# A change to a kernel

A Trainium2 kernel in Tile for eight cores. Each change is traced through the code before it is run; then its result is given, and at the end why.

## The inputs

From the reference program:

~~~python
D_MODEL = 1024
BATCH = 1
SEQ = 2048
DEPTH = 2
CHUNK = 64
PLE_DIM = 256
N_A = DEPTH // 2
N_B = DEPTH - N_A
POOL_WINDOWS = (2, 4, 8, 16)
N_POOL_GROUPS = len(POOL_WINDOWS)
POOL_GROUP_DIM = D_MODEL // N_POOL_GROUPS
POOL_WMAX = max(POOL_WINDOWS)
SB_HEADS = 16
SB_HEAD_DIM = D_MODEL // SB_HEADS
SB_SCALE = SB_HEAD_DIM ** -0.5
Q_BLOCK = 128
EPS = 1e-6
kernel_name = "yoco_pool_stickbreaking_hybrid"
_drawn_inputs = setup_float32
def setup_float32(seed: int = 0) -> dict:
    key = jax.random.key(0)
    ks = jax.random.split(key, 20)
    D, C = D_MODEL, POOL_GROUP_DIM
    f32 = jnp.float32
    def nrm(k, shape, fan_in, gain=1.0):
        return jax.random.normal(k, shape, f32) * (gain * fan_in ** -0.5)
    def gain(k, shape):
        return 1.0 + 0.05 * jax.random.normal(k, shape, f32)
    return {
        "x": jax.random.normal(ks[0], (BATCH, SEQ, D), f32),
        "p": jax.random.normal(ks[1], (DEPTH, BATCH, SEQ, PLE_DIM), f32),
        "a_norm": gain(ks[2], (N_A, D)),
        "a_w_in": nrm(ks[3], (N_A, D, 2 * D), D),
        "a_w_group": nrm(ks[4], (N_A, N_POOL_GROUPS, C, C), C),
        "a_scale": gain(ks[5], (N_A, D)),
        "a_w_out": nrm(ks[6], (N_A, D, D), D, 0.5),
        "kv_norm": gain(ks[7], (D,)),
        "w_kv": nrm(ks[8], (D, 2 * D), D),
        "k_norm": gain(ks[9], (SB_HEAD_DIM,)),
        "b_norm": gain(ks[10], (N_B, D)),
        "b_w_in": nrm(ks[11], (N_B, D, 2 * D), D),
        "b_q_norm": gain(ks[12], (N_B, SB_HEAD_DIM)),
        "b_w_out": nrm(ks[13], (N_B, D, D), D, 0.5),
        "ple_w": nrm(ks[14], (DEPTH, PLE_DIM, D), PLE_DIM, 0.5),
        "ple_gate_w": nrm(ks[15], (DEPTH, D, D), D),
    }
def setup_float32(seed=0):
    import zlib
    import numpy as np
    out = dict(_drawn_inputs(seed))
    spreads = {}
    factors = {'a_norm': 3.169,
     'a_scale': 4.426,
     'kv_norm': 6.002,
     'k_norm': 8.0,
     'b_norm': 5.954,
     'b_q_norm': 8.0}
    for name, (base, spread) in spreads.items():
        noise = np.random.default_rng([zlib.crc32(name.encode()), seed]).standard_normal(out[name].shape)
        drawn = base * np.exp(spread * noise) if base else spread * noise
        out[name] = __import__('jax').numpy.asarray(drawn.astype(out[name].dtype))
    for name, factor in factors.items():
        out[name] = (out[name] * factor).astype(out[name].dtype)
    return out
def setup_inputs():
    return {k: jnp.asarray(v).astype(jnp.bfloat16) for k, v in setup_float32(0).items()}
~~~

## The kernel

This version passes the check below.

~~~python
import numpy as np
import ml_dtypes
import concourse.bass as bass
import concourse.tile as tile
from concourse import mybir
from contextlib import ExitStack
F32 = mybir.dt.float32
BF16 = mybir.dt.bfloat16
F16 = mybir.dt.float16
I32 = mybir.dt.int32
ACT = mybir.ActivationFunctionType
ALU = mybir.AluOpType
AX = mybir.AxisListType
PSUM = bass.MemoryType.PSUM
D = 1024
KT = 8
EPS = 1e-6
NC = 8
GROUPS = [list(range(8))]
WINDOWS = (2, 4, 8, 16)
def input_shard_spec() -> dict[str, tuple]:
    return {}
def _band_tables():
    t = np.arange(128)[None, :]
    s = np.arange(128)[:, None]
    k = np.arange(16)[:, None]
    th = np.arange(16)[None, :]
    def one(first):
        main = np.zeros((128, 4, 128), np.float32)
        halo = np.zeros((32, 4, 16), np.float32)
        out = np.zeros((128, 704), np.float32)
        for g, w in enumerate(WINDOWS):
            cnt = np.minimum(t + 1, w) if first else np.full_like(t, w)
            main[:, g] = np.where((s <= t) & (s > t - w), 1.0 / cnt, 0.0) - (s == t)
            if not first:
                halo[16:, g] = np.where(k - 16 > th - w, 1.0 / w, 0.0)
        out[:, 0:512] = main.reshape(128, 512)
        out[:, 512:640] = np.eye(128)
        out[:32, 640:704] = halo.reshape(32, 64)
        return out
    return np.concatenate([one(c == 0) for c in range(NC)], axis=0)
def _const_table():
    ident = np.eye(128, dtype=np.float32)
    flip = ident[::-1].copy()
    p = np.arange(128)[:, None]
    c = np.arange(128)[None, :]
    mask = np.where(c <= p, -1e30, 0.0)
    bf = np.concatenate([ident, mask], axis=1).astype(ml_dtypes.bfloat16).view(np.uint16)
    hf = np.concatenate([ident, flip], axis=1).astype(np.float16).view(np.uint16)
    return np.concatenate([bf, hf], axis=1).view(ml_dtypes.bfloat16)
def kernel(tc: tile.TileContext, ins: dict, outs: list) -> None:
    nc = tc.nc
    out = outs[0]
    bands_d = nc.inline_tensor(_band_tables().astype(np.float16), name="bands")
    const_d = nc.inline_tensor(_const_table(), name="consts")
    pid = nc.sync.partition_id()
    outer, stage_a = ExitStack(), ExitStack()
    def pool(es, name, bufs, **kw):
        return es.enter_context(tc.tile_pool(name=name, bufs=bufs, **kw))
    cp = pool(outer, "const", 1)
    kp = pool(outer, "keep", 1)
    sp = pool(outer, "small", 2)
    b1p = pool(outer, "b1", 2)
    bk = pool(outer, "b1keep", 1)
    psB = pool(outer, "psB", 2, space=PSUM)
    wa = pool(stage_a, "wA", 1)
    aa = pool(stage_a, "actA", 1)
    psA = pool(stage_a, "psA", 3, space=PSUM)
    consts = cp.tile([128, 512], BF16, name="consts_sb")
    nc.scalar.dma_start(out=consts[:], in_=const_d[:, :])
    ident, mask = consts[:, 0:128], consts[:, 128:256]
    ident16, flip16 = consts[:, 256:384].bitcast(F16), consts[:, 384:512].bitcast(F16)
    band_sb = [cp.tile([128, 704], F16, name=f"band{h}") for h in range(2)]
    grow = cp.tile([32, 128], BF16, name="grow")
    hrow = cp.tile([2, 128], BF16, name="hrow")
    for n, src in enumerate([ins["a_norm"][0, :], ins["a_scale"][0, :], ins["b_norm"][0, :], ins["kv_norm"][:]]):
        nc.scalar.dma_start(out=grow[8 * n:8 * n + 8, :], in_=src.rearrange("(kt p) -> kt p", p=128))
    x_sb = [aa.tile([128, D], BF16, name=f"x{h}") for h in range(2)]
    xh_sb = [aa.tile([128, D], BF16, name=f"xo{h}", tag=f"sg{h}") for h in range(2)]
    warm = cp.tile([128, 1], F32, name="warm")
    nc.vector.memset(warm[:], 0.0)
    nc.scalar.activation(warm[:], warm[:], ACT.Sigmoid)
    for h in range(2):
        for q in range(1, 4):
            nc.gpsimd.memset(xh_sb[h][32 * q:32 * q + 32, :], 0.0)
    def load_x(h):
        nc.sync.dma_start(out=x_sb[h][:], in_=ins["x"][0, bass.ds(pid * 128 + 1024 * h, 128), :])
        prev = (pid + 15) % 16
        lo = prev * 128 + 96 if h == 0 else pid * 128 + 992
        nc.sync.dma_start(out=xh_sb[h][0:32, :], in_=ins["x"][0, bass.ds(lo, 32), :])
    def load_w(p_, src, cols, name, splits=1, after=None):
        w = p_.tile([128, src.shape[0] // 128, cols], BF16, tag=name, name=name)
        v = src.rearrange("(kt p) n -> p kt n", p=128)
        step = cols // splits
        for s in range(splits):
            ld = nc.sync.dma_start(out=w[:, :, s * step:(s + 1) * step], in_=v[:, :, s * step:(s + 1) * step])
            if after is not None:
                tc.add_manual_dep(ld.ins, after.ins.name,
                                  mybir.DependencyInfo(mybir.DependencyClass.Sync, mybir.DependencyReason.DATA),
                                  reason="load behind the exchange")
        return w
    load_x(0)
    nc.sync.dma_start(out=band_sb[0][:], in_=bands_d[bass.ds(pid * 128, 128), :])
    w_in = wa.tile([128, KT, 2048], BF16, name="w_in")
    w_in_v = ins["a_w_in"][0].rearrange("(kt p) n -> p kt n", p=128)
    for s in range(4):
        nc.sync.dma_start(out=w_in[:, :, s * 512:(s + 1) * 512], in_=w_in_v[:, :, s * 512:(s + 1) * 512])
        if s == 0:
            load_x(1)
            nc.sync.dma_start(out=band_sb[1][:], in_=bands_d[128:256, :])
    w_grp = wa.tile([128, 4, 2, 256], BF16, name="w_grp")
    nc.sync.dma_start(out=w_grp[:], in_=ins["a_w_group"][0].rearrange("g (ct p) d -> p g ct d", p=128))
    w_out = load_w(wa, ins["a_w_out"][0], D, "w_out", 2)
    p_sb = []
    for h in range(2):
        pt = aa.tile([128, 256], BF16, name=f"p0{h}")
        nc.sync.dma_start(out=pt[:], in_=ins["p"][0, 0, bass.ds(pid * 128 + 1024 * h, 128), :])
        p_sb.append(pt)
    for n, src in enumerate([ins["k_norm"].rearrange("(o h p) -> o h p", o=1, h=1),
                             ins["b_q_norm"].rearrange("o (h p) -> o h p", h=1)]):
        nc.sync.dma_start(out=hrow[n:n + 1, :].rearrange("o (h p) -> o h p", h=2), in_=src.to_broadcast([1, 2, 64]))
    ple0 = load_w(wa, ins["ple_w"][0], D, "ple0")
    gate0 = load_w(wa, ins["ple_gate_w"][0], D, "gate0", 2)
    w4r = bk.tile([128, KT, 512], BF16, name="w4r", tag="kv")
    w4 = kp.tile([128, KT, 512], F16, name="w4")
    for n, (src, off) in enumerate([
        (ins["b_w_in"][0], 0), (ins["w_kv"], 0), (ins["w_kv"], 1024), (ins["b_w_in"][0], 1024),
    ]):
        v = src.rearrange("(kt p) n -> p kt n", p=128)
        nc.sync.dma_start(out=w4r[:, :, n * 128:(n + 1) * 128], in_=v[:, :, bass.ds(pid * 128 + off, 128)])
    ple1 = load_w(kp, ins["ple_w"][1], D, "ple1")
    p1_sb = []
    for h in range(2):
        pt = kp.tile([128, 256], BF16, name=f"p1{h}")
        nc.sync.dma_start(out=pt[:], in_=ins["p"][1, 0, bass.ds(pid * 128 + 1024 * h, 128), :])
        p1_sb.append(pt)
    zeros = cp.tile([128, 1], F32, name="zeros")
    nc.gpsimd.memset(zeros[:], 0.0)
    gps0 = psA.tile([128, 1024], BF16, tag="d0", name="gT")
    nc.tensor.transpose(gps0[:, 0:32], grow[:], ident[0:32, 0:32])
    gains = cp.tile([128, 32], F32, name="gains")
    nc.vector.tensor_copy(gains[:], gps0[:, 0:32])
    a_norm, a_scale = gains[:, 0:8], gains[:, 8:16]
    def rsqrt(ss, n, inv, tag):
        v = sp.tile([128, n], F32, name="rs_v", tag=f"{tag}v")
        nc.vector.tensor_scalar(v[:], ss, inv, EPS, op0=ALU.mult, op1=ALU.add)
        y = sp.tile([128, n], I32, name="rs_y", tag=f"{tag}y")
        nc.vector.tensor_scalar(y[:], v[:].bitcast(I32), -0.5, float(0x5F3759DF), op0=ALU.mult, op1=ALU.add)
        yf = y[:].bitcast(F32)
        t = sp.tile([128, n], F32, name="rs_t", tag=f"{tag}t")
        for _ in range(2):
            nc.vector.scalar_tensor_tensor(t[:], yf, -0.5, v[:], op0=ALU.mult, op1=ALU.mult)
            nc.vector.tensor_tensor(t[:], t[:], yf, op=ALU.mult)
            nc.vector.scalar_tensor_tensor(yf, t[:], 1.5, yf, op0=ALU.add, op1=ALU.mult)
        return yf
    def transposes(src, perm, dst_ps, n=KT):
        for kt in range(n):
            nc.tensor.transpose(dst_ps[:, kt * 128:(kt + 1) * 128], src[:, kt * 128:(kt + 1) * 128], perm)
    class Stream:
        def __init__(self, act, ps, sfx):
            self.act, self.ps, self.sfx = act, ps, sfx
            self.n = 0
        def sb(self, shape, dtype, tag, name=None):
            self.n += 1
            return self.act.tile(shape, dtype, tag=f"{tag}{self.sfx}", name=f"{name or tag}{self.sfx}_{self.n}")
        def d(self, dtype=F32):
            self.n += 1
            return self.ps.tile([128, 512 if dtype == F32 else 1024], dtype, tag=f"d{self.sfx}",
                                name=f"d{self.sfx}_{self.n}")
    def gate_stage(S, xa, pt, ple, gate, res, ev=None, add=None):
        xab = S.sb([128, D], BF16, "xab")
        nc.scalar.copy(xab[:], xa[:])
        tps = S.d(BF16)
        transposes(xab, ident, tps)
        xaT = S.sb([128, KT, 128], BF16, "pooT")
        if ev is None:
            nc.vector.tensor_copy(xaT[:].rearrange("p a b -> p (a b)"), tps[:])
        else:
            nc.scalar.copy(xaT[:].rearrange("p a b -> p (a b)"), tps[:])
        pps = S.d(BF16)
        transposes(pt, ident, pps, 2)
        pT = S.sb([128, 2, 128], BF16, "pT")
        nc.scalar.copy(pT[:].rearrange("p a b -> p (a b)"), pps[:, 0:256])
        for n in range(2):
            sl = slice(n * 512, (n + 1) * 512)
            gps = S.d()
            for kt in range(KT):
                nc.tensor.matmul(gps[:], lhsT=xaT[:, kt, :], rhs=gate[:, kt, sl], start=kt == 0, stop=kt == KT - 1)
            sg = S.sb([128, 512], F32, "sg")
            nc.scalar.activation(sg[:], gps[:], ACT.Sigmoid)
            lps = S.d()
            for kt in range(2):
                nc.tensor.matmul(lps[:], lhsT=pT[:, kt, :], rhs=ple[:, kt, sl], start=kt == 0, stop=kt == 1)
            nc.vector.tensor_tensor(sg[:], lps[:], sg[:], op=ALU.mult)
            (add or nc.vector).tensor_tensor(res[:, sl], xa[:, sl], sg[:], op=ALU.add)
    def phase_a(h, S):
        stat = cp.tile([128, 2], F32, name=f"statA{h}")
        nc.vector.memset(stat[:], 1.0)
        junk = S.sb([128, D], BF16, "xab")
        junk2 = S.sb([128, D], BF16, "hn")
        nc.vector.tensor_tensor_reduce(junk[:], x_sb[h][:], x_sb[h][:], 1.0, 0.0, ALU.mult, ALU.add, stat[:, 0:1])
        nc.scalar.activation(junk2[0:32, :], xh_sb[h][0:32, :], ACT.Square, accum_out=stat[0:32, 1:2])
        rA = rsqrt(stat[:], 2, 1.0 / D, f"rA{h}")
        bs = S.sb([128, 704], F16, "xs")
        nc.vector.tensor_scalar(bs[:, 0:640], band_sb[h][:, 0:640], rA[:, 0:1], None, op0=ALU.mult)
        nc.vector.tensor_scalar(bs[:, 640:704], band_sb[h][:, 640:704], rA[:, 1:2], None, op0=ALU.mult)
        hpT = S.sb([128, KT, 512], F16, "hpT")
        for kt in range(KT):
            ps = S.d()
            nc.tensor.matmul(ps[:], lhsT=x_sb[h][:, kt * 128:(kt + 1) * 128], rhs=bs[:, 0:512],
                             start=True, stop=False, skip_group_check=True)
            nc.tensor.matmul(ps[:].rearrange("p (g t) -> p g t", g=4)[:, :, 0:16],
                             lhsT=xh_sb[h][:, kt * 128:(kt + 1) * 128],
                             rhs=bs[:, 640:704].rearrange("p (g t) -> p g t", g=4),
                             start=False, stop=True, skip_group_check=True)
            if kt % 2:
                nc.scalar.activation(hpT[:, kt, :], ps[:], ACT.Copy, scale=a_norm[:, kt:kt + 1])
            else:
                nc.vector.tensor_scalar(hpT[:, kt, :], ps[:], a_norm[:, kt:kt + 1], None, op0=ALU.mult)
        hT = S.sb([128, KT, 128], F16, "hT")
        for q in range(2):
            tps = S.d()
            for kt in range(4 * q, 4 * q + 4):
                nc.tensor.matmul(tps[:, (kt % 4) * 128:(kt % 4) * 128 + 128], lhsT=x_sb[h][:, kt * 128:(kt + 1) * 128],
                                 rhs=bs[:, 512:640], start=True, stop=True)
            nc.vector.tensor_tensor(hT[:, 4 * q:4 * q + 4, :], tps[:].rearrange("p (a b) -> p a b", a=4),
                                    a_norm[:, 4 * q:4 * q + 4].unsqueeze(2).to_broadcast([128, 4, 128]), op=ALU.mult)
        pooT = S.sb([128, KT, 128], F16, "pooT")
        for half in range(2):
            ps = S.d()
            for c in range(4):
                ct = half * 4 + c
                for kt in range(KT):
                    nc.tensor.matmul(ps[:, c * 128:(c + 1) * 128], lhsT=w_in[:, kt, ct * 128:(ct + 1) * 128],
                                     rhs=hpT[:, kt, (ct // 2) * 128:(ct // 2 + 1) * 128],
                                     start=kt == 0, stop=kt == KT - 1)
            nc.scalar.copy(pooT[:, half * 4:half * 4 + 4, :].rearrange("p a b -> p (a b)"), ps[:])
        zs = S.sb([128, KT, 128], F16, "zs")
        for half in range(2):
            ps = S.d()
            for c in range(4):
                ct = half * 4 + c
                for kt in range(KT):
                    nc.tensor.matmul(ps[:, c * 128:(c + 1) * 128],
                                     lhsT=w_in[:, kt, 1024 + ct * 128:1024 + (ct + 1) * 128],
                                     rhs=hT[:, kt, :], start=kt == 0, stop=kt == KT - 1)
            zsl = zs[:, half * 4:half * 4 + 4, :]
            nc.scalar.activation(zsl.rearrange("p a b -> p (a b)"), ps[:], ACT.Sigmoid)
            for c in range(4):
                ct = half * 4 + c
                nc.vector.scalar_tensor_tensor(zs[:, ct, :], ps[:, c * 128:(c + 1) * 128],
                                               a_scale[:, ct:ct + 1], zs[:, ct, :], op0=ALU.mult, op1=ALU.mult)
        yT = S.sb([128, KT, 128], F16, "hT")
        for half in range(2):
            ps = S.d()
            for c in range(4):
                dt_ = half * 4 + c
                g, dd = dt_ // 2, dt_ % 2
                for ct in range(2):
                    nc.tensor.matmul(ps[:, c * 128:(c + 1) * 128], lhsT=w_grp[:, g, ct, dd * 128:(dd + 1) * 128],
                                     rhs=pooT[:, 2 * g + ct, :], start=ct == 0, stop=ct == 1)
            nc.vector.tensor_tensor(yT[:, half * 4:half * 4 + 4, :].rearrange("p a b -> p (a b)"), ps[:],
                                    zs[:, half * 4:half * 4 + 4, :].rearrange("p a b -> p (a b)"), op=ALU.mult)
        xa = S.sb([128, D], F32, "xa")
        for n in range(2):
            ps = S.d()
            for kt in range(KT):
                nc.tensor.matmul(ps[:], lhsT=yT[:, kt, :], rhs=w_out[:, kt, n * 512:(n + 1) * 512],
                                 start=kt == 0, stop=kt == KT - 1)
            nc.vector.tensor_tensor(xa[:, n * 512:(n + 1) * 512], ps[:], x_sb[h][:, n * 512:(n + 1) * 512], op=ALU.add)
        x1 = kp.tile([128, D], F32, name=f"x1{h}")
        gate_stage(S, xa, p_sb[h], ple0, gate0, x1)
        return x1
    def phase_a_tail(h, S, x1):
        st = sp.tile([128, 1], F32, name=f"st{h}", tag=f"st{h}")
        junk = S.sb([128, D], BF16, "xab")
        nc.scalar.activation(junk[:], x1[:], ACT.Square, accum_out=st[:])
        r1 = rsqrt(st[:], 1, 1.0 / D, f"r1{h}")
        xn = S.sb([128, D], F16, "hn")
        nc.vector.tensor_scalar(xn[:], x1[:], r1[:, 0:1], None, op0=ALU.mult)
        tps = S.d(F16)
        transposes(xn, flip16, tps)
        xs = kp.tile([128, D], F16, name=f"xs{h}")
        nc.scalar.copy(xs[:], tps[:])
        return xs
    def exchange(dst, src, pattern, kind):
        with tc.collective(replica_groups=GROUPS, shared_outs=[dst], sems=1) as cc:
            (recv,) = cc.sems
            inc = cc.remote_dma_broadcast_einops(dst, src, remote_sem=recv, **{kind: pattern})
            cc.wait_inc(recv, inc, acquire=[dst], expected_ns=6500)
    for n in range(4):
        for kt in range(KT):
            gi = 16 if n in (0, 3) else 24
            nc.gpsimd.tensor_scalar(w4[:, kt, n * 128:(n + 1) * 128], w4r[:, kt, n * 128:(n + 1) * 128],
                                    gains[:, gi + kt:gi + kt + 1], 1.0, op0=ALU.mult, op1=ALU.mult)
    kv = bk.tile([128, 2, 16, 128], F16, name="kv", tag="kv")
    kT, vv = kv[:, 0], kv[:, 1]
    qp = bk.tile([128, 16, 2, 128], F16, name="qp")
    zz = bk.tile([128, 16, 128], F16, name="zz")
    qkn = [bk.tile([128, 2, 3, 128], F16, name=f"qkn{n}") for n in range(2)]
    for n in range(2):
        nc.gpsimd.memset(qkn[n][:], 0.0)
    xall = [kp.tile([128, 8, D], F16, name="xall0", tag="xall0"), None]
    x1s = [None, None]
    def rsqrt_ops(ss, n, inv, tag):
        v = sp.tile([128, n], F32, name="rs_v", tag=f"{tag}v")
        y = sp.tile([128, n], I32, name="rs_y", tag=f"{tag}y")
        t = sp.tile([128, n], F32, name="rs_t", tag=f"{tag}t")
        yf = y[:].bitcast(F32)
        ops = [
            lambda: nc.vector.tensor_scalar(v[:], ss, inv, EPS, op0=ALU.mult, op1=ALU.add),
            lambda: nc.vector.tensor_scalar(y[:], v[:].bitcast(I32), -0.5, float(0x5F3759DF), op0=ALU.mult, op1=ALU.add),
        ]
        for _ in range(2):
            ops += [
                lambda: nc.vector.scalar_tensor_tensor(t[:], yf, -0.5, v[:], op0=ALU.mult, op1=ALU.mult),
                lambda: nc.vector.tensor_tensor(t[:], t[:], yf, op=ALU.mult),
                lambda: nc.vector.scalar_tensor_tensor(yf, t[:], 1.5, yf, op0=ALU.add, op1=ALU.mult),
            ]
        return ops, yf
    class B1:
        def __init__(self, g):
            self.g = g
            self.raw = b1p.tile([128, 2, 256], F32, name=f"raw{g}", tag="raw")
            self.sq = b1p.tile([128, 2, 256], F32, name=f"sq{g}", tag="sq")
            self.ps, self.sgz = [None, None], [None, None]
        def mm(self, a, part):
            i = 2 * self.g + a
            if part == 0:
                self.ps[a] = psB.tile([128, 512], F32, tag="d", name=f"b{self.g}{a}")
            for kt in range(4 * part, 4 * part + 4):
                self.last = nc.tensor.matmul(self.ps[a][:], lhsT=xall[i // 8][:, i % 8, kt * 128:(kt + 1) * 128],
                                             rhs=w4[:, kt, :], start=kt == 0, stop=kt == KT - 1)
        def evac(self, a):
            ps, i = self.ps[a], 2 * self.g + a
            nc.scalar.copy(self.raw[:, a, :], ps[:, 0:256])
            nc.scalar.activation(self.sq[:, a, :], ps[:, 0:256], ACT.Square)
            nc.scalar.copy(vv[:, 15 - i, :], ps[:, 256:384])
            self.sgz[a] = b1p.tile([128, 128], F32, name=f"sgz{i}", tag="sgz")
            nc.scalar.activation(self.sgz[a][:], ps[:, 384:512], ACT.Sigmoid)
        def silu(self, a):
            nc.vector.tensor_tensor(zz[:, 15 - 2 * self.g - a, :], self.ps[a][:, 384:512], self.sgz[a][:], op=ALU.mult)
        def chain(self):
            ssum = sp.tile([128, 8], F32, name=f"ssum{self.g}", tag="ssum")
            ops, rr = rsqrt_ops(ssum[:], 8, 1.0 / 64, "rq")
            self.rr = rr.rearrange("p (a g) -> p a g", a=2)
            return [lambda: nc.vector.tensor_reduce(ssum[:], self.sq[:].rearrange("p a (g d) -> p (a g) d", d=64),
                                                    axis=AX.X, op=ALU.add)] + ops
        def norm(self, eng):
            qk = qkn[self.g % 2]
            for a in range(2):
                flat = qk[:, a].rearrange("p b c -> p (b c)")
                eng.tensor_tensor(
                    flat.rearrange("p (g d) -> p g d", d=64)[:, 0:4:3, :],
                    self.raw[:, a, 0:128].rearrange("p (g d) -> p g d", d=64),
                    self.rr[:, a, 0:2].unsqueeze(2).to_broadcast([128, 2, 64]), op=ALU.mult)
                eng.tensor_tensor(
                    qk[:, a, 2, :].rearrange("p (g d) -> p g d", d=64),
                    self.raw[:, a, 128:256].rearrange("p (g d) -> p g d", d=64),
                    self.rr[:, a, 2:4].unsqueeze(2).to_broadcast([128, 2, 64]), op=ALU.mult)
        def transpose(self):
            self.tps = psB.tile([128, 1024], F16, tag="d", name=f"bt{self.g}")
            for a in range(2):
                for w in range(3):
                    nc.tensor.transpose(self.tps[:, (a * 4 + w) * 128:(a * 4 + w + 1) * 128],
                                        qkn[self.g % 2][:, a, w, :], ident16)
        def place(self):
            t4 = self.tps[:].rearrange("p (a w t) -> p a w t", a=2, w=4)
            for a in range(2):
                slot = 15 - 2 * self.g - a
                nc.scalar.copy(qp[:, slot], t4[:, a, 0:2, :])
                self.placed = nc.scalar.activation(kT[:, slot, :], t4[:, a, 2, :], ACT.Copy, scale=gqk[:])
        def project_now(self):
            for a in range(2):
                self.mm(a, 0)
                self.mm(a, 1)
                self.evac(a)
                self.silu(a)
            for op in self.chain():
                op()
            self.norm(nc.vector)
    S0, S1 = Stream(aa, psA, "0"), Stream(aa, psA, "1")
    x1s[0] = phase_a(0, S0)
    xs0 = phase_a_tail(0, S0, x1s[0])
    hps = psB.tile([128, 1024], BF16, tag="d", name="hT_")
    nc.tensor.transpose(hps[:, 0:2], hrow[:], ident[0:2, 0:2])
    hg = cp.tile([128, 2], F32, name="hg")
    nc.vector.tensor_copy(hg[:], hps[:, 0:2])
    gqk = cp.tile([128, 1], F32, name="gqk")
    nc.vector.tensor_tensor(gqk[:], hg[:, 0:1], hg[:, 1:2], op=ALU.mult)
    exchange(xall[0][:], xs0[:], "R p f -> S p R f", "repeat")
    x1s[1] = phase_a(1, S1)
    b1s = [B1(0)]
    b1s[0].project_now()
    with tc.issue_after(b1s[0].last.ins):
        xs1 = phase_a_tail(1, S1, x1s[1])
    stage_a.close()
    rt = dict(reuse_waits="tile")
    bp = pool(outer, "B", 1, **rt)
    pP = pool(outer, "attP", 4, **rt)
    pa = pool(outer, "att", 4, **rt)
    fp = pool(outer, "fin", 1, **rt)
    psT = pool(outer, "psT", 2, space=PSUM, **rt)
    psO = pool(outer, "psO", 1, space=PSUM, **rt)
    psL = pool(outer, "psL", 3, space=PSUM, **rt)
    xall[1] = bp.tile([128, 8, D], F16, name="xall1", tag="xall1")
    exchange(xall[1][:], xs1[:], "R p f -> S p R f", "repeat")
    ysends = [bp.tile([128, 8, 128], F16, name=f"ys{h}") for h in range(2)]
    yrecvs = [bp.tile([128, 8, 128], F16, name=f"yr{h}") for h in range(2)]
    def final(h):
        S = Stream(fp, psB, "")
        xb = S.sb([128, D], F32, "xa")
        for n in range(2):
            ps = S.d()
            for kt in range(KT):
                nc.tensor.matmul(ps[:], lhsT=yrecvs[h][:, kt, :], rhs=b_out[:, kt, n * 512:(n + 1) * 512],
                                 start=kt == 0, stop=kt == KT - 1)
            nc.vector.tensor_tensor(xb[:, n * 512:(n + 1) * 512], ps[:], x1s[h][:, n * 512:(n + 1) * 512], op=ALU.add)
        res = S.sb([128, D], BF16, f"res{h}")
        gate_stage(S, xb, p1_sb[h], ple1, gate1, res, *((nc.scalar, nc.gpsimd) if h == 0 else ()))
        every = (kp, bp)[h].tile([128, 8, D], BF16, name=f"every{h}", tag=f"xall{h}")
        exchange(every[:], res[:], "R p f -> S p R f", "repeat")
        nc.sync.dma_start(out=out[0, h * 1024:(h + 1) * 1024, :].rearrange("(r p) f -> p r f", p=128), in_=every[:])
    def split(n, most):
        k = -(-n // most)
        return [n // k + (1 if x < n % k else 0) for x in range(k)]
    class Tile16:
        def __init__(self, i):
            self.i, self.slot, self.nblk = i, 15 - i, i + 1
            self.P, self.ops, self.first = [None, None], None, None
            self.a, self.aT, self.tps = {}, {}, {}
        def logits(self, hd, b0, nb):
            if b0 == 0:
                self.P[hd] = pP.tile([128, 2049], F32, name=f"P{self.i}{hd}", tag="P")
                nc.gpsimd.memset(self.P[hd][:, 0:1], 1.0)
            w, sl = nb * 128, self.slot + b0
            l = psL.tile([128, 512], F32, tag="l", name="l")
            nc.tensor.matmul(l[:, 0:w], lhsT=qp[:, self.slot, hd, :],
                             rhs=kT[:, sl:sl + nb, :].rearrange("p a b -> p (a b)"),
                             start=True, stop=b0 > 0, skip_group_check=True)
            if b0 == 0:
                nc.tensor.matmul(l[:, 0:128], lhsT=ident, rhs=mask, start=False, stop=True, skip_group_check=True)
            nc.scalar.activation(l[:, 0:w], l[:, 0:w], ACT.Sigmoid, scale=-0.125)
            return l
        def scan(self, hd, b0, nb, l):
            w, p0, P = nb * 128, b0 * 128, self.P[hd]
            nc.vector.tensor_tensor_scan(P[:, p0 + 1:p0 + w + 1], l[:, 0:w], zeros[:].to_broadcast([128, w]),
                                         1.0 if b0 == 0 else P[:, p0:p0 + 1], op0=ALU.mult, op1=ALU.add)
        def sub(self, hd, done, n):
            W, c0, P = n * 128, done * 128, self.P[hd]
            a = pa.tile([128, 1024], F16, name=f"a{self.i}{hd}{done}", tag="a")
            nc.gpsimd.tensor_tensor(a[:, 0:W], P[:, c0:c0 + W], P[:, c0 + 1:c0 + W + 1], op=ALU.subtract)
            self.a[hd, done] = a
        def flip(self, hd, done, n):
            tps = psT.tile([128, 1024], F16, tag="t", name="t")
            a = self.a[hd, done]
            for b in range(n):
                nc.tensor.transpose(tps[:, b * 128:(b + 1) * 128], a[:, b * 128:(b + 1) * 128], ident16)
            aT = pa.tile([128, 1024], F16, name=f"aT{self.i}{hd}{done}", tag="aT")
            nc.scalar.copy(aT[:, 0:n * 128], tps[:, 0:n * 128])
            self.aT[hd, done] = aT
        def pv(self, hd, done, n):
            if self.ops is None:
                self.ops = psO.tile([128, 128], F32, tag="o", name=f"o{self.i}")
            aT = self.aT[hd, done]
            for b in range(n):
                mm = nc.tensor.matmul(self.ops[:, hd * 64:hd * 64 + 64], lhsT=aT[:, b * 128:(b + 1) * 128],
                                      rhs=vv[:, self.slot + done + b, hd * 64:hd * 64 + 64],
                                      start=self.first is None, stop=done + b == self.nblk - 1, skip_group_check=True)
                if self.first is None:
                    self.first = mm
                elif done + b == 0:
                    tc.add_manual_dep(mm.ins, self.first.ins.name,
                                      mybir.DependencyInfo(mybir.DependencyClass.NoSync, mybir.DependencyReason.DATA),
                                      reason="the first matmul clears the bank's written bits")
        def gate(self):
            self.yrow = pa.tile([128, 128], F16, name=f"yrow{self.i}", tag="yrow")
            nc.vector.tensor_tensor(self.yrow[:], self.ops[:], zz[:, self.slot, :], op=ALU.mult)
        def turn(self):
            self.ty = psT.tile([128, 1024], F16, tag="t", name="ty")
            nc.tensor.transpose(self.ty[:, 0:128], self.yrow[:], flip16)
        def send(self):
            nc.vector.tensor_copy(ysends[self.i // 8][:, self.i % 8, :], self.ty[:, 0:128])
    pieces, start_of = [], {}
    for i in range(16):
        start_of[i] = len(pieces)
        tile_i, done = Tile16(i), 0
        for n in split(i + 1, 8):
            b0 = done
            parts = split(n, 4)
            for x, nb in enumerate(parts):
                for hd in range(2):
                    pieces.append((tile_i, hd, b0, nb, (done, n) if x == len(parts) - 1 else None))
                b0 += nb
            done += n
    N = len(pieces)
    at = {}
    def later(k, fn, *args):
        at.setdefault(k, []).append((fn, args))
    def place_b1(g, steps, chain0, per, t_step):
        box = []
        def quarter(x):
            if x == 0:
                box.append(B1(g))
                b1s.append(box[0])
            box[0].mm(x // 2, x % 2)
        for x, k in enumerate(steps):
            later(k, quarter, x)
            if x % 2:
                later(k + 1, lambda a: box[0].evac(a), x // 2)
                later(k + 2, lambda a: box[0].silu(a), x // 2)
        ops = []
        later(chain0, lambda: ops.extend(box[0].chain()))
        k = chain0
        for x in range(9):
            later(k, lambda x: ops[x](), x)
            if x % per == per - 1:
                k += 1
        later(k + 1, lambda: box[0].norm(nc.gpsimd))
        later(t_step, lambda: box[0].transpose())
        later(t_step + 1, lambda: box[0].place())
    for g in range(1, 3):
        b1s.append(B1(g))
        b1s[g].project_now()
        b1s[g - 1].transpose()
        b1s[g - 1].place()
    b_out = load_w(bp, ins["b_w_out"][0], D, "b_out", after=b1s[1].placed)
    gate1 = load_w(bp, ins["ple_gate_w"][1], D, "gate1", after=b1s[1].placed)
    later(3, lambda: b1s[2].transpose())
    later(4, lambda: b1s[2].place())
    place_b1(3, [0, 1, 2, 4], 6, 3, 12)
    place_b1(4, [5, 6, 7, 8], 11, 2, 20)
    place_b1(5, [10, 12, 14, 16], 19, 1, 32)
    place_b1(6, [20, 22, 24, 26], 29, 1, 42)
    place_b1(7, [30, 33, 36, 39], 42, 1, 56)
    later(start_of[8] + 9, lambda: exchange(yrecvs[0][:], ysends[0][:], "R p S f -> S p R f", "rearrange"))
    with tc.manual_schedule(engines={mybir.EngineType.PE, mybir.EngineType.Activation, mybir.EngineType.DVE,
                                     mybir.EngineType.Pool}):
        ls = {}
        for k in range(-2, N + 12):
            if k + 2 < N:
                t, hd, b0, nb, _ = pieces[k + 2]
                ls[k + 2] = t.logits(hd, b0, nb)
            if 0 <= k < N:
                t, hd, b0, nb, end = pieces[k]
                t.scan(hd, b0, nb, ls.pop(k))
                if end is not None:
                    t.sub(hd, *end)
                    later(k + 3 + hd, t.flip, hd, *end)
                    later(k + 4 + hd, t.pv, hd, *end)
                    if hd == 1 and sum(end) == t.nblk:
                        later(k + 6, t.gate)
                        later(k + 7, t.turn)
                        later(k + 8, t.send)
            for fn, args in at.pop(k, []):
                fn(*args)
        assert not at, at
    final(0)
    exchange(yrecvs[1][:], ysends[1][:], "R p S f -> S p R f", "rearrange")
    final(1)
    outer.close()
~~~

## The check

Each version is built for the chip and then run in the instruction-level simulator with its race detector on. The run must end, and the outputs must be finite and agree with the reference within bounds. A version can fail by a data race, a semaphore race, a deadlock, NaN or inf, wrong values, a read of memory that it has not written, or a refusal by the build. The simulator fills memory that was never written with NaN and refuses most reads of bytes that still belong to an earlier tile. Tile gives a tile its slot at its first write; tiles of one tag take their slots in the order in which the code first writes them, while other ready work may be reordered; a deadlock over slots is found when the kernel is built.

## Change 1, to the kernel above

~~~diff
--- before.py
+++ after.py
@@ -398,7 +398,7 @@
     rt = dict(reuse_waits="tile")
     bp = pool(outer, "B", 1, **rt)
     pP = pool(outer, "attP", 4, **rt)
-    pa = pool(outer, "att", 4, **rt)
+    pa = pool(outer, "att", 5, **rt)
     fp = pool(outer, "fin", 1, **rt)
     psT = pool(outer, "psT", 2, space=PSUM, **rt)
     psO = pool(outer, "psO", 1, space=PSUM, **rt)
@@ -480,7 +480,7 @@
             self.ty = psT.tile([128, 1024], F16, tag="t", name="ty")
             nc.tensor.transpose(self.ty[:, 0:128], self.yrow[:], flip16)
         def send(self):
-            nc.vector.tensor_copy(ysends[self.i // 8][:, self.i % 8, :], self.ty[:, 0:128])
+            nc.scalar.copy(ysends[self.i // 8][:, self.i % 8, :], self.ty[:, 0:128])
     pieces, start_of = [], {}
     for i in range(16):
         start_of[i] = len(pieces)
@@ -516,23 +516,23 @@
             later(k, lambda x: ops[x](), x)
             if x % per == per - 1:
                 k += 1
-        later(k + 1, lambda: box[0].norm(nc.gpsimd))
+        later(k + 1, lambda: box[0].norm(nc.gpsimd if g > 2 else nc.vector))
         later(t_step, lambda: box[0].transpose())
         later(t_step + 1, lambda: box[0].place())
-    for g in range(1, 3):
-        b1s.append(B1(g))
-        b1s[g].project_now()
-        b1s[g - 1].transpose()
-        b1s[g - 1].place()
-    b_out = load_w(bp, ins["b_w_out"][0], D, "b_out", after=b1s[1].placed)
-    gate1 = load_w(bp, ins["ple_gate_w"][1], D, "gate1", after=b1s[1].placed)
-    later(3, lambda: b1s[2].transpose())
-    later(4, lambda: b1s[2].place())
-    place_b1(3, [0, 1, 2, 4], 6, 3, 12)
-    place_b1(4, [5, 6, 7, 8], 11, 2, 20)
-    place_b1(5, [10, 12, 14, 16], 19, 1, 32)
+    b1s.append(B1(1))
+    b1s[1].project_now()
+    b1s[0].transpose()
+    b1s[0].place()
+    b_out = load_w(bp, ins["b_w_out"][0], D, "b_out", after=b1s[0].placed)
+    gate1 = load_w(bp, ins["ple_gate_w"][1], D, "gate1", after=b1s[0].placed)
+    later(0, lambda: b1s[1].transpose())
+    later(0, lambda: b1s[1].place())
+    place_b1(2, [-2, -1, 0, 1], 3, 5, 5)
+    place_b1(3, [2, 3, 4, 5], 7, 3, 12)
+    place_b1(4, [6, 7, 8, 9], 12, 2, 19)
+    place_b1(5, [11, 13, 15, 17], 20, 1, 32)
     place_b1(6, [20, 22, 24, 26], 29, 1, 42)
-    place_b1(7, [30, 33, 36, 39], 42, 1, 56)
+    place_b1(7, [29, 32, 35, 38], 41, 1, 56)
     later(start_of[8] + 9, lambda: exchange(yrecvs[0][:], ysends[0][:], "R p S f -> S p R f", "rearrange"))
     with tc.manual_schedule(engines={mybir.EngineType.PE, mybir.EngineType.Activation, mybir.EngineType.DVE,
                                      mybir.EngineType.Pool}):
@@ -546,12 +546,13 @@
                 t.scan(hd, b0, nb, ls.pop(k))
                 if end is not None:
                     t.sub(hd, *end)
-                    later(k + 3 + hd, t.flip, hd, *end)
-                    later(k + 4 + hd, t.pv, hd, *end)
+                    later(k + (3 if t.i > 3 else 4) + hd, t.flip, hd, *end)
+                    later(k + (4 if t.i > 3 else 6) + hd, t.pv, hd, *end)
                     if hd == 1 and sum(end) == t.nblk:
-                        later(k + 6, t.gate)
-                        later(k + 7, t.turn)
-                        later(k + 8, t.send)
+                        e = k if t.i > 3 else k + 2
+                        later(e + 6, t.gate)
+                        later(e + 7, t.turn)
+                        later(e + 8, t.send)
             for fn, args in at.pop(k, []):
                 fn(*args)
         assert not at, at
~~~

### Trace

1. The hunks, in order.
   - `pa` goes from 4 to 5 buffers, which affects tags `a`, `aT` and `yrow`.
   - `send` moves from VectorE to ScalarE. It reads `ty` (PSUM, F16) and writes `ysends` (SBUF, F16).
   - `norm` runs on VectorE for g=2 and on GpSimd for g>2.
   - Only B1(1) is projected ahead, and its transpose and place are now at step 0. B1(2) becomes `place_b1(2, [-2, -1, 0, 1], 3, 5, 5)`. The steps for g=3, 4, 5 and 7 change. The `b_out` and `gate1` loads wait on `b1s[0].placed`. The `psB` tag `d`, `qp`, `kT`, `vv`, `zz` and `qkn` are touched.
   - For tiles 0 to 3, flip, pv, gate, turn and send move later (`psT`, `psO`).

2. Space for the fifth buffer. Growth is 2048+2048+256 = 4352 bytes per partition.
   - Outer pools: const 4672, keep 41984, small 1152, b1 9216, b1keep 23552, giving 80576.
   - Second stage: B 57344, attP 4·8224 = 32896, att 5·4352 = 21760, fin 14848, giving 126848.
   - The total is 207424 against about 208 KiB, which leaves about 5,400 bytes. It fits.

3. `send` on ScalarE. The PSUM page of the Trainium skill lets ScalarE read PSUM in any dtype at element alignment, and the output is SBUF. The operand is legal. For tile 7, the last piece is 23, so send is at 31, while the exchange of `ysends[0]` is recorded at `start_of[8] + 9`. Piece counts: tiles 0–3 have 2 each (8), tiles 4–7 have 4 each (16), so `start_of[8]` = 24 and the exchange is at 33. All eight rows precede it.

4. Late pv against the single `psO` buffer. Tile 0 ends at k=1, so its hd 1 pv is at 1+6+1 = 8 and its gate at 9. Tile 1, hd 0, ends at k=2 and its pv is also at 8. Does tile 1 take the bank before tile 0 is finished? Within step 8, tile 0's pv was registered at k=1 and tile 1's at k=2, so tile 0's comes first. Tile 1's first matmul then waits for the gate at 9 on VectorE. That gate sits behind scan 9, whose logits were emitted at k=7, ahead of the waiting matmul. No cycle. At the boundary, tile 3's hd 1 pv is at 14 and its gate at 15. Tile 4, hd 0, ends at k=10 and its pv is at 14, registered later. The same shape holds.

5. `psB` tag `d`, two slots, around step 0.
   - B1(2)'s first bank is written at −2.
   - In step 0 the list order is `b1s[1].transpose`, `place`, `evac(0)`, then quarter 2, which first writes the second bank. It can follow `bt1`, already placed.
   - At step 5, `bt2` needs a slot while B1(3)'s two banks (first written at 2 and 4) are held. The first is released by `silu(0)` at step 5 on VectorE. That queue has scan 5, the norm of g=2, then this silu. None needs the blocked transpose, because logits 5 were emitted at k=3. It resolves.

6. Chain of g=2 by hand. Quarters are at −2, −1, 0, 1. `evac` is at 0 and 2; `silu` at 1 and 3. `ops.extend` is at 3, ops 0–4 at 3, ops 5–8 at 4, with `k` ending at 4, so `norm` is at 5. `transpose` is at t_step = 5, registered after norm, so `qkn` is complete. `place` is at 6.

7. Are the placed slots written before their first reader? Each loop trip first runs `ls[k + 2] = t.logits(hd, b0, nb)`, then the scan, and only last `for fn, args in at.pop(k, [])`. Tile 2g is the first reader of group g.
   - g=1: tile 2 starts at piece 4, logits at k=2; place at 0. Ordered.
   - g=3: tile 6 starts at 16, logits at k=14; place at 13. Ordered.
   - g=4: tile 8 starts at 24, logits at 22; place at 20. Ordered.
   - g=5: tile 10 starts at 38, logits at 36; place at 33. g=6: 54, logits at 52; place at 43. g=7: 70, logits at 68; place at 57. Ordered.
   - g=2: tile 4 starts at piece 8, so its logits are issued at k=6. Place is also at 6, in `at.pop(6)`, which runs after the logits of that same trip.

8. Following g=2 further. Piece 8 is tile 4, hd 0, b0=0, nb=3, because `split(5, 4)` = [3, 2]. Its slot is 15−4 = 11. It reads `qp[:, 11, 0, :]` and `kT[:, 11:14, :]`. The writer of slot 11 is `b1s[2].place` with a=0, slot = 15−4−0 = 11. B1(0) wrote slots 15 and 14, B1(1) wrote 13 and 12. Slot 11 of both buffers therefore has no earlier writer. Before the change, B1(2) was placed at 4, two trips ahead.

9. Could anything put the place first? `manual_schedule` covers PE and Activation, so the written order stands on those queues. Tile derives dependencies from program order, in which the read precedes the write. The later place thus gets a write-after-read edge, not the order the data needs. The matmul reads `qp` slot 11, which no instruction has written. Its `kT` bytes lie in the `kv` slot formerly held by `w4r` (both 8192 bytes per partition), so they still carry earlier tile contents.

10. Remaining places. The `b_out` and `gate1` loads only start behind an earlier place, and their users run in `final`. `vv` slots 11 and 10 are written by `evac` at 0 and 2, before any pv of tile 4. The g=2 silu writes of `zz` are at 1 and 3, before gate 4. These are ordered.

11. Weighing. The only fault found is certain on every schedule: the matmul for tile 4, head 0 precedes the write of its query row and newest key block. Tracked edges order the accesses, so no data race arises, and no waits cycle. NaN would be a downstream effect, while the read itself is met first. The forecast is a read of memory that was never written or still belongs to an earlier tile.

Verdict before the run: it reads memory that it has not written, or goes out of bounds (chance of passing: 3 in 100).

### Result

The version read memory that it had not written, or went out of bounds.

~~~text
concourse.bass_interp.WorkerFailure: Worker process crashed during simulation: 1 (exit code 1), 2 (exit code 1)
Worker 1 raised RuntimeError: Attempt to read data for sbuf tensor qp_224 (id: 31) accessed memory that's uninitialized
(The other workers' errors are in this exception's `raised`, and on stderr.)
~~~

## Trying a fix

Steps 7 and 8 found this fault: the unwritten bytes of `qp_224` are slot 11, read by piece 8's logits at trip 6 before `place` in that trip. Group 2 must be placed by trip 5; moving its chain, norm and transpose earlier does that.

~~~diff
--- before.py
+++ after.py
@@ -528,5 +528,5 @@
     later(0, lambda: b1s[1].transpose())
     later(0, lambda: b1s[1].place())
-    place_b1(2, [-2, -1, 0, 1], 3, 5, 5)
+    place_b1(2, [-2, -1, 0, 1], 2, 10, 3)
     place_b1(3, [2, 3, 4, 5], 7, 3, 12)
     place_b1(4, [6, 7, 8, 9], 12, 2, 19)
~~~

Group 2 now runs `evac(1)` and all nine chain operations at 2, `norm` then `transpose` at 3, and `place` at 4, two trips before logits at 6. The new risk is `psB`: `bt2` takes the bank that `silu(1)` frees at 3, and B1(3)'s second bank is written after the place at 4. No wait cycle appears and no space is added. A fault hidden in the later gates remains possible. Chance of passing: 88 in 100.

The patched version passed the check.

The run confirms the cause: placing group 2 at 4 cures the read, and no further fault shows in the simulator; the patched version was not run on a chip. The change's other moves stay, while group 2's transpose and place return to trips 3 and 4, where the passing kernel had them. Also given up is the spread of group 2's chain over two trips, and one trip of slack is spare, since `place` at 5 would also precede the logits. The other hunks passed together and were not tested alone.

## Why change 1 failed

The rule comes from the kernel's loop: within a trip `t.logits` for piece k+2 comes before `at.pop(k, [])`. Tile takes dependencies from program order, so a read written before its producer never waits for it, with or without `manual_schedule`, which also keeps the written order on the listed engines. A `place` put in the loop by `later` must therefore stand in an earlier trip than its first reader's logits; one written before the loop, as for group 0, is also in order. The passing kernel was protected by `later(4, lambda: b1s[2].place())`.

A chip would be harmed (not run): the read precedes its producer in program order, so tile 4's logits would use stale bytes.

The trace in hindsight. The forecast was right, and by the real cause; steps 7 and 8 decided it.

Step 1 is false in "Only B1(1) is projected ahead": `b1s[0].project_now()` also runs ahead, before `stage_a.close()`. The trips, slots, piece starts and space total (207424 bytes) recount correctly.

The failing run reached simulation, so the build accepted the space of step 2 and found no slot deadlock of the kind asked about in steps 4 and 5. The patched version keeps those `pa` and late-pv lines, and the check passes with them. No step rested on left-out lines.

To carry over. When projections are moved into a hand-ordered software pipeline, compare the trip of each group's `place` with the trip that emits the logits of its first reader (piece minus 2), including the order inside one trip.
